# A change to a kernel

A Trainium2 kernel in raw Bass. Each change is traced through the code before it is run; then its result is given, and at the end why.

## The inputs

From the reference program:

~~~python
D_MODEL = 1024
BATCH = 1
SEQ = 512
DEPTH = 2
MLSTM_HEADS = 4
MLSTM_DH = 64
MLSTM_CHUNK = 64
CONV_K = 4
HGRN_HEADS = 4
HGRN_DK = 64
HGRN_DV = 64
HGRN_CHUNK = 32
SWA_Q_HEADS = 8
SWA_KV_HEADS = 2
SWA_DH = 64
WINDOW = 128
ROPE_THETA = 500000.0
ROT_DIM = SWA_DH // 4
D_FF = 4 * D_MODEL
PLE_DIM = 256
EPS = 1e-6
MLSTM_W = MLSTM_HEADS * MLSTM_DH
HGRN_KW = HGRN_HEADS * HGRN_DK
HGRN_VW = HGRN_HEADS * HGRN_DV
SWA_QW = SWA_Q_HEADS * SWA_DH
SWA_KVW = SWA_KV_HEADS * SWA_DH
MIX_W = MLSTM_W + HGRN_VW + SWA_QW
IN_SPLITS = (MLSTM_W, MLSTM_W, MLSTM_W, MLSTM_W, MLSTM_HEADS, MLSTM_HEADS,
             HGRN_KW, HGRN_KW, HGRN_VW, HGRN_VW, SWA_QW, SWA_KVW, SWA_KVW)
IN_W = 4 * MLSTM_W + 2 * MLSTM_HEADS + 2 * HGRN_KW + 2 * HGRN_VW + SWA_QW + 2 * SWA_KVW
N_MEM = 256
HEAD_DIM = 64
ROT_DIM_2 = HEAD_DIM // 4
NEG_INF = -1e30
N_MIXERS = 3
A_HEADS = D_MODEL // HEAD_DIM
A_WIDTH = A_HEADS * HEAD_DIM
A_PATTERNS = ((128, 1), (512, 4), (2048, 16))
A_BLOCK = 64
def setup_inputs(seed=0):
    out = dict(first_inputs(seed))
    for name, value in second_inputs(seed + 1).items():
        if name != "x":
            out[name + "_2"] = value
    return out
def setup_inputs(seed=0):
    import zlib
    import numpy as np
    out = dict(_drawn_inputs(seed))
    spreads = {}
    factors = {'mlstm_conv_b': 6.901,
     'mlstm_norm_g': 3.26,
     'hgrn_lb_logits': 8.0,
     'hgrn_norm_g': 3.203,
     'swa_q_norm_g': 8.0,
     'swa_k_norm_g': 8.0,
     'swa_sinks': 47.648,
     'ple_norm_g': 7.457,
     'ple_post_norm_g': 2.795,
     'b_lam_q1_2': 64.0,
     'b_lam_k1_2': 64.0,
     'b_lam_q2_2': 200.0,
     'b_lam_k2_2': 8.0,
     'b_sub_g_2': 15.405,
     'mix_pre_g_2': 2.777,
     'mix_post_g_2': 3.032,
     'mem_pre_g_2': 3.566,
     'mem_post_g_2': 3.25,
     'ffn_post_g_2': 3.587}
    for name, (base, spread) in spreads.items():
        noise = np.random.default_rng([zlib.crc32(name.encode()), seed]).standard_normal(out[name].shape)
        drawn = base * np.exp(spread * noise) if base else spread * noise
        out[name] = jnp.asarray(drawn.astype(out[name].dtype))
    for name, factor in factors.items():
        out[name] = (out[name] * factor).astype(out[name].dtype)
    return out
~~~

## The kernel

This version passes the check below. Parts that the changes do not touch are left out, as marked.

~~~python
from contextlib import ExitStack
import numpy as np
import concourse.bass as bass
from concourse import mybir
F32 = mybir.dt.float32
F32R = mybir.dt.float32r
I32 = mybir.dt.int32
U8 = mybir.dt.uint8
ALU = mybir.AluOpType
ACT = mybir.ActivationFunctionType
P = 128
S = 512
ST = S // P
# ... lines 14 to 21 left out
BIG = 1e30
KU = 8
RAW, SPLIT = 4, 2
H4, H8 = 256, 512
_O = dict(mq=0, mk=256, mv=512, mo=768, mi=1024, mf=1028, hq=1032, hf=1288, hi=1544, hg=1800,
          sq=2056, sk=2568, sv=2696)
def win_columns():
    r = lambda a, n: list(range(a, a + n))
    cols = r(_O["mq"], 256) + r(_O["mk"], 256) + r(_O["mo"], 256) + r(_O["hq"], 256)
    cols += r(_O["hf"], 256) + r(_O["hg"], 256) + r(_O["sq"], 512)
    cols += r(_O["sk"], 64) * 2 + r(_O["sk"] + 64, 64) * 2
    cols += r(_O["mv"], 256) + r(_O["hi"], 256) + r(_O["sv"], 128)
    cols += r(_O["mi"], 4) + [-1] * 28 + r(_O["mf"], 4) + [-1] * 92
    return cols
T_MQ, T_MK, T_MO, T_HQ, T_HF, T_HG, T_SQ, T_SK, T_MV, T_HI, T_SV, T_GATE = 0, 2, 4, 6, 8, 10, 12, 16, 18, 20, 22, 23
# ... lines 37 to 60 left out
def constants():
# ... lines 62 to 67 left out
    heads = np.zeros((12, 768), np.float32)
    heads[np.arange(768) // 64, np.arange(768)] = 1.0
# ... lines 70 to 74 left out
    band = np.where((k > q) & (k <= q + P), 0.0, -BIG).astype(np.float32)
    delta = np.arange(P)[:, None] - (np.arange(896)[None, :] - 384)
    count = (abs(delta) <= 64) * 1 + ((delta % 4 == 0) & (abs(delta) <= 256)) + ((delta % 16 == 0) & (abs(delta) <= 1024))
# ... lines 78 to 85 left out
    small = np.concatenate([np.eye(P, dtype=np.float32), rot, band, tri, halves, unit8], axis=1)
    return dict(c_small=small, c_heads=heads, c_dilated=dilated,
                c_level=np.ascontiguousarray(level.transpose(1, 0, 2)).reshape(P, 8 * P))
class Counts:
    def __init__(self, eng):
        self.eng, self.n, self.reg, self.per = eng, {}, None, {}
        self.unit = self.next = self.groups = self.squares = 0
        self.per_units = 0
    def count(self, sem, more=1):
        n = self.n[sem.name] = self.n.get(sem.name, 0) + more
        per = self.per.get(sem.name, 0) if self.reg is not None else 0
        return self.reg * per + n if per else n
    def by_unit(self, value, times=1):
        return self.reg * (self.per_units * times) + value if self.reg is not None else value
    def begun(self, value):
        return value > 0 or self.reg is not None
# ... lines 102 to 107 left out
    def pick(self, first, stride):
        return first if self.reg is None else self.reg * stride + first
class _Loop:
    def __init__(self, c, times, per, units):
        self.c, self.times, self.units = c, times, units
        self.per = {sem.name: n for sem, n in per.items()}
        self.fori = c.eng.Fori(0, times)
    def __enter__(self):
        c = self.c
        c.reg = self.fori.__enter__()
        c.per, c.per_units = self.per, self.units
    def __exit__(self, *a):
        self.fori.__exit__(*a)
        c = self.c
        c.reg = None
        for name, per in self.per.items():
            c.n[name] = c.n.get(name, 0) + (self.times - 1) * per
# ... lines 125 to 134 stand in the diff
        sem = lambda name: ctx.enter_context(nc.semaphore(name))
        top = [(nc.sbuf_base + 63) // 64 * 64]
        def place(name, shape, dt=F32, at=None):
            size = int(np.prod(shape[1:])) * (1 if dt == U8 else 4)
            if at is None:
                at, top[0] = top[0], top[0] + (size + 63) // 64 * 64
            return nc.alloc_sbuf_tensor_at(name, shape, dt, offset=at)
        def region(size):
            at, top[0] = top[0], top[0] + size
            return at
        KB = 1024
# ... lines 146 to 155 left out
        v = place("v", [P, ST, D], F32, at_v)
# ... lines 157 to 163 left out
        ident, rot, band, tri = (small[:, a:b] for a, b in ((0, 128), (128, 256), (256, 512), (512, 640)))
# ... lines 165 to 176 left out
        stat_n, stat_d, stat_s = der[:, 32:40], der[:, 40:48], der[:, 48:56]
        eps_big = der[:, 3:4]
        def in_a(name, shape, kb, dt=F32):
            return place(name, shape, dt, at_a + int(kb * KB))
        def in_b(name, shape, kb, dt=F32):
            return place(name, shape, dt, at_b + int(kb * KB))
        pos_i = in_a("pos_i", [P, S], 0, I32)
        ang = in_a("ang", [P, 3, S], 2)
        h_lp = in_a("h_lp", [P, 2, S], 0)
        h_ls = in_a("h_ls", [P, 2, S], 4)
        h_q = in_a("h_q", [P, 2, 2, S], 8)
        h_k = in_a("h_k", [P, 2, 2, S], 16)
        h_key = in_a("h_key", [P, 2, S], 24)
        h_neg = in_a("h_neg", [P, 2, S], 28)
        h_d = in_b("h_d", [P, 4, ST, P], 0)
        h_o1 = in_b("h_o1", [P, 4, 2, P], 8)
        h_o2 = in_b("h_o2", [P, 4, 2, 2 * P], 12)
        m_row = in_b("m_row", [P, 8, S], 0)
        m_end = in_b("m_end", [P, 2, S], 16)
        m_t = in_b("m_t", [P, 2, S], 20)
        m_w = in_b("m_w", [P, 2, S], 24)
        m_s = in_b("m_s", [P, 2, S], 28)
        m_col = in_a("m_col", [P, 16], 0)
        m_den = in_a("m_den", [P, 2, S], 1)
        m_rec = in_a("m_rec", [P, 2, S], 5)
        n_sq = in_a("n_sq", [P, 8, S], 0)
        n_row = in_a("n_row", [16, 2, S], 16)
# ... lines 204 to 210 stand in the diff
        SUM_BANK = 2
        loaded, x_loaded, stored = sem("loaded"), sem("x_loaded"), sem("stored")
        w_landed = [sem(f"w_landed{i}") for i in range(RAW)]
        w_hi_ready, w_lo_ready, unit_done, bank_free = sem("w_hi_ready"), sem("w_lo_ready"), sem("unit_done"), sem("bank_free")
        x_ready, a_hi_ready, a_ready = sem("x_ready"), sem("a_hi_ready"), sem("a_ready")
        h_hi_ready, h_ready = sem("h_hi_ready"), sem("h_ready")
        act_made, f_ready, y_zero = sem("act_made"), sem("f_ready"), sem("y_zero")
        sq_ready, sq_added, sum_ready, root_ready, recip_ready = (
            sem("sq_ready"), sem("sq_added"), sem("sum_ready"), sem("root_ready"), sem("recip_ready"))
        ple_landed, mem_first_landed, mem_landed, pos_landed, dil_landed = sem("ple_landed"), sem("mem_first_landed"), sem("mem_landed"), sem("pos_landed"), sem("dil_landed")
        met = {n: sem(f"met_{n}") for n in ("pe", "act", "dve", "pool")}
# ... lines 222 to 234 left out
        scores_ready, max_ready, exp_ready, norm_ready = sem("scores_ready"), sem("max_ready"), sem("exp_ready"), sem("norm_ready")
        transposed, probs_t_ready, out_ready, out_taken = sem("transposed"), sem("probs_t_ready"), sem("out_ready"), sem("out_taken")
        def col(name, layer=0, k=0):
            base, width = VCOL[name]
            return vec[:, base + layer * width + k:base + layer * width + k + 1]
        def operands(stack, layer):
            return (b_op, a_op) if stack == 1 and layer == 1 else (a_op, b_op)
        def f32(ap):
            return ap.bitcast(F32)
        def half(t, p, cols):
            return t[64 * p:64 * p + 64, cols]
        def qs(q):
            return slice(q * P, (q + 1) * P)
        def swa(layer):
            def scores(h, q, c):
# ... lines 250 to 263 stand in the diff
            return [(slice(0, S), v[:, kt, vc], prob_t[:, h % 2, kt, :], kt == 0, kt == n - 1) for kt in range(n)]
        def dilated():
# ... lines 266 to 275 stand in the diff
                return [(y[r, h, qs(q)], y[r, 8 + h, :])]
            return Attention(8, 2, 0.125, all_keys(ST), scores, None, None,
                             lambda h: [(slice(0, P), pv(h, slice(P * h, P * h + P), ST), o[:, h, :])])
        kv_y = y[:, 8:16, :].rearrange("p t (a s) -> p (t a) s", a=2)
        def cross_attention():
            def scores(h, q, c):
                return [(y[:, 2 * h + i, qs(q)], kv_y[:, 2 * h + i, :]) for i in range(2)]
            return Attention(4, 1, 0.0625, all_keys(2), scores, None, None,
                             lambda h: [(slice(0, P), pv(h, slice(P * t, P * t + P), 2), o[:, t, :])
                                        for t in (2 * h, 2 * h + 1)])
        block = ctx.enter_context(nc.Block())
        @block.sync
        def _(sp):
# ... lines 289 to 304 left out
            for n, kt in STREAM:
                if runs and runs[-1][1] == kt:
                    runs[-1][0] += n
                else:
                    runs.append([n, kt])
            for n, kt in runs:
                turns = n // RAW
                if c.unit == 0:
                    for j in range(RAW):
                        load_unit(j, kt * P)
                    turns -= 1
                if turns:
                    with c.loop(turns, {}, RAW):
                        for j in range(RAW):
                            load_unit(j, kt * P)
# ... lines 320 to 324 left out
        def _(pe):
            c = Counts(pe)
            mm = pe.matmul
            att = dict(n=0, t=0, o=0)
# ... lines 329 to 333 left out
            def unit(op, kt=8, cols=S, ready=None):
# ... lines 335 to 339 left out
                for k in range(kt):
                    if ready is not None:
                        pe.wait_ge(ready, c.count(ready))
                    ks = slice(k * P, (k + 1) * P)
                    for n, (w, t) in enumerate(((w_hi, hi), (w_hi, lo), (w_lo, hi))):
                        last = mm(bank[u % 2][:, 0:cols], w[:, u % SPLIT, ks], t[:, k, 0:cols],
                                  start=(k == 0 and n == 0), stop=(k == kt - 1 and n == 2))
                last.then_inc(unit_done, 1)
                c.unit += 1
            def sum_squares(cols=S):
                pe.wait_ge(sq_added, c.count(sq_added, 8))
                if c.groups > 0:
                    pe.wait_ge(root_ready, c.groups)
                c.groups += 1
                mm(bank[SUM_BANK][:, 0:cols], ones.broadcast_to([P, P]), sq_sum[:, 0:cols],
                   start=True, stop=True).then_inc(sum_ready, 1)
            def values(tiles):
                for t in tiles:
                    if att["t"] - 1 > 0:
                        pe.wait_ge(probs_t_ready, att["t"] - 1)
                    for tb in range(t.shape[-1] // P):
                        last = pe.transpose(bank[T_BANK[att["t"] % 2]][:, qs(tb)], t[:, qs(tb)], ident)
                    last.then_inc(transposed, 1)
                    att["t"] += 1
            def attention(a):
                def scores(g):
                    h, q = a.groups[g]
                    for comp in range(a.comps):
                        n = att["n"]
                        if n - 3 > 0:
                            pe.wait_ge(exp_ready, n - 3)
                        ops = a.scores(h, q, comp)
                        for i, (l, r) in enumerate(ops):
                            last = mm(bank[S_BANK[n % 4]][:, 0:r.shape[-1]], l, r,
                                      start=(i == 0), stop=(i == len(ops) - 1))
                        last.then_inc(scores_ready, 1)
                        att["n"] += 1
                def outputs(h, tiles):
                    if tiles > 0:
                        pe.wait_ge(probs_t_ready, tiles)
                    for rows, mms, _ in a.outputs(h):
                        if att["o"] - 1 > 0:
                            pe.wait_ge(out_taken, att["o"] - 1)
                        for cols, l, r, start, stop in mms:
# ... lines 384 to 397 stand in the diff
                    for i in range(len(a.key_tiles(q))):
# ... lines 399 to 407 stand in the diff
                    last = mm(bank[5][0:rows, :], window(j), n_sq[:, j, :], start=(j == 0), stop=(j == tiles - 1))
                last.then_inc(n_summed, 1)
                pe.wait_ge(n_recip_made, c.since(n_recip_made, 1))
                for j in range(tiles):
                    if j - 1 > 0:
                        pe.wait_ge(n_applied, c.since(n_applied, j - 1))
                    mm(bank[6 + j % 2][:, :], spread(j), n_row[0:rows, 1, :], start=True, stop=True).then_inc(n_spread, 1)
                c.add(n_squared, tiles)
                c.add(n_recip_made, 1)
                c.add(n_applied, tiles)
                meet()
            def head_norm64(tiles):
                head_norm(tiles, 2 * tiles, lambda j: halves[:, 10 - 2 * j:10 - 2 * j + 2 * tiles],
                          lambda j: heads_c[0:2 * tiles, qs(j)])
            def rope(tiles):
                for j, t in enumerate(tiles):
                    if j - 1 > 0:
                        pe.wait_ge(sin_taken, c.since(sin_taken, j - 1))
                    mm(bank[j % 2][:, :], rot, y[:, t, :], start=True, stop=True).then_inc(rotated, 1)
                c.add(sin_taken, len(tiles))
            def load(l):
                sum_squares(MEM)
                pe.wait_ge(lam_made, c.count(lam_made))
                mm(bank[3][:, 0:2], ones.broadcast_to([P, P]), lam_e, start=True, stop=True).then_inc(lam_summed, 1)
# ... lines 432 to 440 left out
            def mlstm():
                for tb in range(ST):
                    mm(bank[5][:, 4 * tb:4 * tb + 4], m_row[0:4, 3, qs(tb)], ident[0:4, 0:4], start=True, stop=True)
                for p in range(2):
                    last = mm(bank[6 + p][:, :], heads_c[0:4, qs(p)], m_row[0:4, 5, :], start=True, stop=True)
                last.then_inc(cols_made, 1)
                meet()
                blocks = [(h, j) for h in range(4) for j in range(ST)]
                def scores(n):
                    h, j = blocks[n]
                    r = slice(64 * (h % 2), 64 * (h % 2) + 64)
                    if j == 0:
                        if 4 * (h - 1) > 0:
                            pe.wait_ge(m_gap_made, c.since(m_gap_made, 4 * (h - 1)))
                        mm(bank[2 + h % 2][:, :], heads_c[0:4, 64 * h:64 * h + 1].broadcast_to([4, P]),
# ... lines 456 to 458 left out
                    mm(bank[n % 2][:, j * P:], y[r, T_MK + h // 2, qs(j)], y[r, T_MQ + h // 2, j * P:],
                       start=True, stop=True).then_inc(m_scored, 1)
                scores(0)
                for n, (h, j) in enumerate(blocks):
                    if n + 1 < len(blocks):
                        scores(n + 1)
                    pe.wait_ge(m_s_made, c.since(m_s_made, n + 1))
                    r = slice(64 * (h % 2), 64 * (h % 2) + 64)
                    w = m_s[:, n % 2, j * P:]
                    num, den = bank[6 - 2 * (h // 2)], bank[7 - 2 * (h // 2)]
                    mm(num[r, j * P:], v[:, j, 64 * h:64 * h + 64], w, start=(j == 0), stop=(j == 3))
                    mm(den[r, j * P:], ones.broadcast_to([P, 64]), w, start=(j == 0), stop=(j == 3)).then_inc(m_summed, 1)
# ... lines 471 to 473 left out
            def hgrn():
                meet()
                for lev in range(10):
                    if lev < 9:
                        pe.wait_ge(h_ops_made, c.since(h_ops_made, lev + 1))
                    for h in range(4):
                        n = 4 * lev + h
                        r = slice(64 * (h % 2), 64 * (h % 2) + 64)
# ... lines 482 to 487 left out
                        if lev == 7:
                            pairs = [(qs(0), qs(0), qs(1)), (qs(1), qs(2), qs(3))]
                        elif lev == 8:
                            late = slice(2 * P, 4 * P)
                            pairs = [(slice(0, 2 * P), qs(0), late), (late, qs(1), late)]
                        else:
                            pairs = [(qs(i), qs(i), qs(i)) for i in range(ST)]
                        for cols, ks, ls in pairs:
                            last = mm(bank[n % 4][:, cols], k_[:, ks], q_[:, ls], start=True, stop=True)
                        last.then_inc(h_scored, 1)
# ... lines 498 to 500 left out
                late = slice(2 * P, 4 * P)
                for h in range(4):
                    r = slice(64 * (h % 2), 64 * (h % 2) + 64)
                    vc = slice(256 + 64 * h, 320 + 64 * h)
                    terms = [(qs(i), i, h_d[:, h, i, :]) for i in range(ST)]
                    terms += [(qs(1), 0, h_o1[:, h, 0, :]), (qs(3), 2, h_o1[:, h, 1, :]),
                              (late, 0, h_o2[:, h, 0, :]), (late, 1, h_o2[:, h, 1, :])]
                    for i, (cols, kt, rhs) in enumerate(terms):
                        last = mm(bank[6 + h // 2][r, cols], v[:, kt, vc], rhs, start=(i == 0),
                                  stop=(i == len(terms) - 1), skip_group_check=True)
                last.then_inc(h_summed, 1)
                meet()
            def mix1(l):
                meet()
                values([y[:, t, :] for t in range(T_MV, T_SV + 1)])
# ... lines 516 to 542 left out
            def proj(l):
                h = operands(1, l)[1]
                pe.wait_ge(h_ready, c.count(h_ready, 2))
                for j in range(8):
                    unit(h, kt=2)
# ... lines 548 to 556 left out
            def mix2(l):
# ... lines 558 to 561 left out
                values([y[:, 16 + t, :] for t in range(8)])
# ... lines 563 to 565 left out
                if l == 1:
                    head_norm(8, 8, lambda j: unit8[:, 7 - j:15 - j], lambda j: ident[0:8, j:j + 1].broadcast_to([8, P]))
            def kv(l):
                h = operands(2, l)[1]
                unit(h, cols=MEM, ready=h_ready)
                for _ in range(3):
                    unit(h, cols=MEM)
                with c.loop(3, {}, 4):
                    for _ in range(4):
                        unit(h, cols=MEM)
# ... lines 576 to 581 left out
            def cross(l):
                meet()
                values([kv_y[:, 8 + t, :] for t in range(8)])
# ... lines 585 to 587 left out
            def ffn2(l):
# ... lines 589 to 591 left out
                def chunk(tiles):
# ... lines 593 to 595 left out
                    for _ in range(8):
                        unit(h, kt=tiles)
# ... lines 598 to 622 left out
        def _(act):
            c = Counts(act)
            f = act.activation
            att = dict(n=0, t=0, o=0, group=[], outs=[])
# ... lines 627 to 631 left out
            widths = [kt * P for n, kt in STREAM for _ in range(n)]
            def split_hi():
# ... lines 634 to 639 left out
                f(w_hi[:, u % SPLIT, 0:widths[u]], w_raw[:, u % RAW, 0:widths[u]], ACT.Copy).then_inc(w_hi_ready, 1)
                c.next += 1
            def step(work=None, before=None):
                split_hi()
                if before is not None:
                    before()
                if work is not None:
# ... lines 647 to 650 left out
            def square(src, cols=S):
# ... lines 652 to 654 left out
                f(sq[:, n % 2, 0:cols], src, ACT.Square).then_inc(sq_ready, 1)
                c.squares += 1
            def root_of_mean(cols=S):
                act.wait_ge(sum_ready, c.count(sum_ready))
                if c.groups > 0:
                    act.wait_ge(recip_ready, c.groups)
                c.groups += 1
                f(root[:, 0:cols], bank[SUM_BANK][:, 0:cols], ACT.Sqrt, bias=eps, scale=1.0 / D).then_inc(root_ready, 1)
            def round_x(dst, k, gain, wait=True):
                if wait:
                    act.wait_ge(x_ready, c.count(x_ready))
                f(dst[0][:, k, :], x[:, k, :], ACT.Copy, scale=gain).then_inc(a_hi_ready, 1)
                square(x[:, k, :])
            def values(n, tok=ST):
                for i in range(n):
                    act.wait_ge(transposed, c.count(transposed))
                    f(v[:, 0:tok, qs(i)], bank[T_BANK[att["t"] % 2]][:, 0:tok * P].rearrange("p (a b) -> p a b", a=tok),
                      ACT.Copy).then_inc(probs_t_ready, 1)
                    att["t"] += 1
            def attention(a):
                def exps(g):
                    h, q = a.groups[g]
                    nk = P * len(a.key_tiles(q))
                    for comp in range(a.comps):
                        n = att["n"]
                        s = n % 8
                        act.wait_ge(max_ready, c.count(max_ready))
                        if n >= 4:
                            if att["group"][n - 4] + 1 > 0:
                                act.wait_ge(transposed, att["group"][n - 4] + 1)
                        last = f(prob[:, n % 4, 0:nk], bank[S_BANK[n % 4]][:, 0:nk], ACT.Exp, bias=stat_n[:, s:s + 1],
                                 scale=a.scale, accum_out=stat_d[:, s:s + 1])
# ... lines 687 to 700 stand in the diff
                    nk = len(a.key_tiles(q))
                    f(prob_t[:, h % 2, 0:nk, qs(q)],
                      bank[T_BANK[att["t"] % 2]][:, 0:nk * P].rearrange("p (a b) -> p a b", a=nk),
                      ACT.Copy).then_inc(probs_t_ready, 1)
                    att["t"] += 1
# ... lines 706 to 711 stand in the diff
                        act.wait_ge(n_clamped, c.since(n_clamped, j + 1))
                    f(n_sq[:, j, :], src(j), ACT.Square, scale=scale).then_inc(n_squared, 1)
                c.add(n_clamped, tiles if clamped else 0)
                act.wait_ge(n_summed, c.count(n_summed))
                f(n_row[0:rows, 0, :], bank[5][0:rows, :], ACT.Sqrt, bias=(eps if bias is None else bias)[0:rows, :],
                  scale=1.0 / width).then_inc(n_root_made, 1)
                meet()
            def load(l):
                act.wait_ge(loaded, 64)
                act.wait_ge(mem_first_landed, 16)
                act.wait_ge(lam_made, c.count(lam_made))
# ... lines 723 to 726 left out
                f(lam_e, bank[3][:, 0:2], ACT.Exp).then_inc(lam_exp, 1)
                f(lb[:, 2:4], lb[:, 0:2], ACT.Sigmoid)
                f(one_lb[:, 2:4], lb[:, 0:2], ACT.Sigmoid, scale=-1.0)
                act.drain()
                f(lb[:, 0:2], lb[:, 0:2], ACT.Copy, scale=0.0).then_inc(lam_exp, 1)
# ... lines 732 to 749 left out
            def tables():
                act.wait_ge(angles_made, c.count(angles_made))
                f(sin_t[:, :], ang[:, 0, :], ACT.Sin)
                f(cos_t[:, :], ang[:, 2, :], ACT.Sin, bias=half_pi, scale=-1.0)
            def mlstm():
                act.wait_ge(cols_made, c.count(cols_made))
                f(m_col[:, :], bank[5][:, 0:16], ACT.Copy)
                for p in range(2):
                    f(m_end[:, p, :], bank[6 + p][:, :], ACT.Copy)
                meet()
                for n in range(16):
# ... lines 761 to 764 left out
                    f(m_w[:, n % 2, j * P:], m_t[:, n % 2, j * P:], ACT.Exp, scale=-1.0).then_inc(m_w_made, 1)
# ... lines 766 to 768 left out
                for p in range(2):
                    f(m_den[:, p, :], bank[7 - 2 * p][:, :], ACT.Abs).then_inc(m_den_made, 1)
                meet()
            def hgrn():
# ... lines 773 to 785 left out
                for p in range(2):
                    f(o[:, 2 + p, :], bank[6 + p][:, :], ACT.Copy)
                meet()
            def mix1(l):
# ... lines 790 to 792 left out
                values(5)
# ... lines 794 to 798 left out
                f(h_neg[:, :, :], y[:, T_HF:T_HF + 2, :], ACT.Sigmoid, scale=-1.0)
# ... lines 800 to 815 left out
            def round_o(stack, l):
                h = operands(stack, l)[1]
                for k in range(DT):
                    f(h[0][:, k, :], o[:, k, :], ACT.Copy).then_inc(h_hi_ready, 1)
# ... lines 820 to 824 left out
            def ffn1(l):
                a, h = operands(1, l)
                def chunk(first=False, last=False):
# ... lines 828 to 833 left out
                    for k in range(8):
                        step((lambda u: round_x(a, k, col("ple_g", l, k))) if last else None)
# ... lines 836 to 838 left out
                chunk(last=True)
            def proj(l):
                h = operands(1, l)[1]
                act.wait_ge(ple_landed, c.count(ple_landed, 16))
                for k in range(2):
                    f(h[0][:, k, :], ple[:, k, :], ACT.Copy).then_inc(h_hi_ready, 1)
# ... lines 845 to 872 left out
            def post(l, name):
                root_of_mean()
                for k in range(8):
                    if name is not None:
                        round_x(a_op, k, col(name[0], name[1], k))
            def mix2(l):
# ... lines 879 to 882 left out
                values(8)
# ... lines 884 to 888 left out
            def kv(l):
                h = operands(2, l)[1]
                act.wait_ge(mem_landed, c.count(mem_landed, 16))
                for k in range(DT):
                    f(h[0][:, k, 0:MEM], mem[:, k, :], ACT.Copy, scale=col("mem_kv", l, k)).then_inc(h_hi_ready, 1)
# ... lines 894 to 903 left out
            def cross(l):
                meet()
                values(8, 2)
# ... lines 907 to 909 left out
            def ffn2(l):
                h = operands(2, l)[1]
                root_of_mean()
                def chunk(tiles, last=False):
                    for j in range(tiles):
# ... lines 915 to 917 left out
                        def hidden(u):
                            act.wait_ge(f_ready, c.count(f_ready))
                            f(h[0][:, j, :], y[:, 20 + j % 2, :], ACT.Copy).then_inc(h_hi_ready, 1)
                        step(silu)
                        step(hidden)
                    for k in range(8):
# ... lines 924 to 926 left out
                        step(squares if last else None)
                with c.loop(2, {f_ready: 8}, 24):
                    chunk(8)
                chunk(6, last=True)
# ... lines 931 to 949 left out
        def _(dve):
            c = Counts(dve)
            tt, ts, stt = dve.tensor_tensor, dve.tensor_scalar, dve.scalar_tensor_tensor
            att = dict(n=0, o=0)
            widths = [kt * P for n, kt in STREAM for _ in range(n)]
# ... lines 955 to 959 left out
            def split_lo():
# ... lines 961 to 964 left out
                w = slice(0, widths[u])
                tt(w_lo[:, u % SPLIT, w], w_raw[:, u % RAW, w], f32(w_hi[:, u % SPLIT, w]), ALU.subtract).then_inc(w_lo_ready, 1)
                c.next += 1
            def step(work):
# ... lines 969 to 971 left out
                work(u, bank[u % 2])
                c.unit += 1
            def recip(dst, cols=S):
                dve.wait_ge(root_ready, c.count(root_ready))
                dve.reciprocal(dst[:, 0:cols], root[:, 0:cols]).then_inc(recip_ready, 1)
                dve.drain()
            def lo_x(dst, k, gain):
                dve.wait_ge(a_hi_ready, c.count(a_hi_ready))
                stt(dst[1][:, k, :], x[:, k, :], gain, f32(dst[0][:, k, :]), ALU.mult, ALU.subtract).then_inc(a_ready, 1)
# ... lines 981 to 985 left out
            def attention(a):
                def maxima(g):
                    h, q = a.groups[g]
                    nk = P * len(a.key_tiles(q))
                    for _ in range(a.comps):
                        n = att["n"]
                        b, s = bank[S_BANK[n % 4]][:, 0:nk], stat_n[:, n % 8:n % 8 + 1]
                        dve.wait_ge(scores_ready, c.count(scores_ready))
                        if a.mask is not None:
                            dve.tensor_tensor_reduce(out=b, in0=b, in1=a.mask(q), scale=1.0, scalar=-3e38,
# ... lines 996 to 999 left out
                        if a.sink is not None:
                            l, hh = a.sink(h)
                            ts(s, s, -a.scale, neg_sink[:, 8 * l + hh:8 * l + hh + 1], ALU.mult, ALU.min).then_inc(max_ready, 1)
                        else:
                            ts(s, s, -a.scale, None, ALU.mult).then_inc(max_ready, 1)
                        att["n"] += 1
                def normalise(g):
                    h, q = a.groups[g]
                    nk = P * len(a.key_tiles(q))
                    dve.wait_ge(exp_ready, c.count(exp_ready, a.comps))
                    ns = [n0 + g * a.comps + i for i in range(a.comps)]
                    for n in ns:
                        d = stat_d[:, n % 8:n % 8 + 1]
                        if a.sink is not None:
# ... lines 1014 to 1019 stand in the diff
                        ts(p0, p0, d0, None, ALU.mult).then_inc(norm_ready, 1)
                    else:
                        p1, d1 = prob[:, ns[1] % 4, 0:nk], stat_d[:, ns[1] % 8:ns[1] % 8 + 1]
                        ts(p1, p1, d1, lam, ALU.mult, ALU.mult)
                        dve.drain()
                        stt(p0, p0, d0, p1, ALU.mult, ALU.subtract).then_inc(norm_ready, 1)
                def take(h):
                    for rows, _, dst in a.outputs(h):
# ... lines 1028 to 1033 stand in the diff
                    maxima(g)
                for g, (h, q) in enumerate(a.groups):
# ... lines 1036 to 1044 stand in the diff
                dve.drain().then_inc(n_recip_made, 1)
                for j in range(tiles):
                    dve.wait_ge(n_spread, c.count(n_spread))
                    apply(j, bank[6 + j % 2])
                meet()
            def rope(tiles):
                for j, t in enumerate(tiles):
                    dve.wait_ge(rotated, c.since(rotated, j + 1))
                    tt(r_t[:, j % 2, :], bank[j % 2][:, :], sin_t[:, :], ALU.mult).then_inc(sin_taken, 1)
                    dve.drain()
                    dve.wait_ge(cos_taken, c.since(cos_taken, j + 1))
                    tt(y[:, t, :], y[:, t, :], r_t[:, j % 2, :], ALU.add)
                c.add(rotated, len(tiles))
                c.add(cos_taken, len(tiles))
            def load(l):
# ... lines 1060 to 1069 left out
                ts(neg_sink, vec[:, b:b + 16], -1.0, None, ALU.mult)
# ... lines 1071 to 1074 left out
                ts(lam, lam_e[:, 0:1], lam_e[:, 1:2], float(0.8 - 0.6 * np.exp(-0.3)), ALU.subtract, ALU.add)
# ... lines 1076 to 1091 left out
            def tables():
# ... lines 1093 to 1096 left out
                ts(r, t, col("inv_freq"), None, ALU.mult)
                dve.drain()
                ts(t, r, float(1 / _TWO_PI), MAGIC, ALU.mult, ALU.add)
                dve.drain()
                ts(t, t, MAGIC, None, ALU.subtract)
# ... lines 1102 to 1105 left out
                ts(r, r, 3.1415925, -3.1415925, ALU.min, ALU.max)
# ... lines 1107 to 1109 left out
            def gates_first(l):
                g = y[32:36, T_GATE, :]
                b = VCOL["f_b"][0] + l
                ts(m_row[0:4, 0, :], g, vec[32:36, b:b + 1], None, ALU.add)
                dve.drain()
                ts(m_row[0:4, 1, :], m_row[0:4, 0, :], 0.0, None, ALU.min)
# ... lines 1116 to 1118 left out
            def gates_second():
# ... lines 1120 to 1131 left out
                ts(row(5), row(5), -1.0, 88.0, ALU.mult, ALU.min)
                dve.drain().then_inc(gates_made, 1)
            def conv(l, t):
                w = lambda j: col("conv_w", l, 4 * j + t)
                u, acc = y[:, T_MQ + t, :], o[:, t, :]
                ts(acc, u, w(3), col("conv_b", l, t), ALU.mult, ALU.add)
                for back in (1, 2, 3):
                    dve.drain()
                    last = stt(acc[:, back:], u[:, :S - back], w(3 - back), acc[:, back:], ALU.mult, ALU.add)
                last.then_inc(conv_made, 1)
            def mlstm():
                meet()
                def gap(n):
# ... lines 1145 to 1148 left out
                    ts(m_t[:, n % 2, j * P:], bank[2 + h % 2][:, j * P:], m_col[:, 4 * j + h:4 * j + h + 1], 0.0,
                       ALU.subtract, ALU.max).then_inc(m_gap_made, 1)
                gap(0)
                for n in range(16):
# ... lines 1153 to 1158 left out
                    stt(m_s[:, n % 2, j * P:], bank[n % 2][:, j * P:], 0.125, m_w[:, n % 2, j * P:],
# ... lines 1160 to 1164 left out
                for p in range(2):
# ... lines 1166 to 1170 left out
                    tt(o[:, p, :], bank[6 - 2 * p][:, :], m_rec[:, p, :], ALU.mult)
                meet()
            def hgrn(l):
                for t in range(2):
                    k = 2 * l + t
                    ts(h_key[:, t, :], h_neg[:, t, :], one_lb[:, k:k + 1], None, ALU.mult)
                    ts(y[:, T_HF + t, :], y[:, T_HF + t, :], one_lb[:, k:k + 1], lb[:, k:k + 1], ALU.mult, ALU.add)
                dve.drain()
                last = ts(y[:, T_HF:T_HF + 2, :], y[:, T_HF:T_HF + 2, :], 2.0 ** -63, None, ALU.max)
                last.then_inc(h_f_made, 1)
                meet()
                def take(lev):
                    for h in range(4):
                        n = 4 * lev + h
                        dve.wait_ge(h_scored, c.since(h_scored, n + 1))
                        b = bank[n % 4]
                        if lev == 7:
                            last = dve.tensor_copy(h_o1[:, h, :, :], b[:, 0:2 * P].rearrange("p (a b) -> p a b", a=2))
                        elif lev == 8:
                            last = dve.tensor_copy(h_o2[:, h, :, :], b[:, :].rearrange("p (a b) -> p a b", a=2))
                        else:
                            m = level[:, min(lev, 7), :].unsqueeze(1).broadcast_to([P, ST, P])
                            last = dve.copy_predicated(h_d[:, h, :, :], m, b[:, :].rearrange("p (a b) -> p a b", a=ST))
                        last.then_inc(h_taken, 1)
                for lev in range(10):
# ... lines 1196 to 1210 left out
                    if lev:
                        take(lev - 1)
                take(9)
# ... lines 1214 to 1247 left out
            def add_to_x(k, final):
                def work(u, b):
                    tt(x[:, k, :], x[:, k, :], b[:, :], ALU.add).then_inc(bank_free, 1)
                    if final is not None:
# ... lines 1252 to 1259 left out
            def ffn1(l):
                a, h = operands(1, l)
                def chunk(last=False):
# ... lines 1263 to 1267 left out
                    for k in range(8):
                        step(add_to_x(k, (a, col("ple_g", l, k)) if last else None))
# ... lines 1270 to 1273 left out
                chunk(last=True)
# ... lines 1275 to 1303 left out
            def post(name, l, gain):
                recip(r_post)
                for k in range(8):
# ... lines 1307 to 1309 left out
                    if k and gain is not None:
                        lo_x(a_op, k - 1, col(gain[0], gain[1], k - 1))
                if gain is not None:
# ... lines 1313 to 1318 left out
            def mix2(l):
# ... lines 1320 to 1327 left out
                if l == 1:
                    cut = 1.8446743e19
                    for j in range(8):
                        ts(n_sq[:, j, :], o[:, j, :], cut, -cut, ALU.min, ALU.max).then_inc(n_clamped, 1)
                    dve.wait_ge(n_root_made, c.count(n_root_made))
                    dve.reciprocal(n_row[0:8, 1, :], n_row[0:8, 0, :])
                    scale = 2.0 ** -32 * (1.0 - float(0.8 - 0.6 * np.exp(-0.3)))
                    ts(e_sq[0:8, 0, :], bank[5][0:8, :], 2.0 ** 64, scale, ALU.is_lt, ALU.mult)
# ... lines 1336 to 1338 left out
                    for j in range(8):
                        dve.wait_ge(n_spread, c.count(n_spread))
                        stt(o[:, j, :], bank[6 + j % 2][:, :], col("sub_g"), o[:, j, :], ALU.mult, ALU.mult).then_inc(n_applied, 1)
# ... lines 1342 to 1406 left out
        def _(pool):
# ... lines 1408 to 1413 left out
            def add_squares(cols=S):
                for k in range(8):
                    n = c.squares
                    pool.wait_ge(sq_ready, c.count(sq_ready))
                    s = sq[:, n % 2, 0:cols]
                    if k == 0:
                        if c.groups > 0:
                            pool.wait_ge(sum_ready, c.groups)
                        pool.tensor_copy(sq_sum[:, 0:cols], s).then_inc(sq_added, 1)
                    else:
                        pool.tensor_tensor(sq_sum[:, 0:cols], sq_sum[:, 0:cols], s, ALU.add).then_inc(sq_added, 1)
                    pool.drain()
                    c.squares += 1
                c.groups += 1
            def rope(tiles):
                for j, t in enumerate(tiles):
# ... lines 1430 to 1436 left out
            def mix1(l):
# ... lines 1438 to 1442 left out
                for n in range(16):
                    j = n % 4
                    pool.wait_ge(m_w_made, c.count(m_w_made))
                    w = m_w[:, n % 2, qs(j)]
# ... lines 1447 to 1460 left out
            def mix2(l):
                meet()
                if l == 0:
                    positions("positions_2")
                    meet()
                    pool.dma_start(dil[:, :], dram["c_dilated"]).then_inc(dil_landed, 16)
# ... lines 1467 to 1508 left out
def units(w, kt=KU):
# ... lines 1510 to 1514 left out
def pack_weights(i):
    out = []
    cols = np.array(win_columns())
# ... lines 1518 to 1535 left out
def pack_vectors(i):
    cols = np.array(win_columns())
# ... lines 1538 to 1577 left out
~~~

## The check

Each version is built for the chip and then run in the instruction-level simulator with its race detector on. The run must end, and the outputs must be finite and agree with the reference within bounds. A version can fail by a data race, a semaphore race, a deadlock, NaN or inf, wrong values, a read of memory that it has not written, or a refusal by the build. The simulator fills memory that was never written with NaN and refuses most reads of bytes that still belong to an earlier tile.

## Change 1, to the kernel above

~~~diff
--- before.py
+++ after.py
@@ -125,10 +125,16 @@
         c.unit += (self.times - 1) * self.units
         c.next += (self.times - 1) * self.units
 class Attention:
-    def __init__(self, heads, comps, scale, key_tiles, scores, mask, sink, outputs):
+    def __init__(self, heads, comps, scale, key_tiles, scores, mask, sink, outputs, values=None, first_tile=0):
         self.heads, self.comps, self.scale = heads, comps, scale
         self.key_tiles, self.scores, self.mask, self.sink, self.outputs = key_tiles, scores, mask, sink, outputs
         self.groups = [(h, q) for h in range(heads) for q in range(ST)]
+        self.values, self.first_tile = values, first_tile
+    def tile(self, g):
+        return g + (max(0, (g - 2) // 8) if self.values else 0)
+    def turned(self, g):
+        h, q = self.groups[g]
+        return h // 2 - 1 if self.values and h and h % 2 == 0 and q == 1 else None
 def build(nc, dram, out):
     ctx = ExitStack()
     with ctx:
@@ -204,7 +210,9 @@
         e_sq = in_a("e_sq", [P, 2, S], 24)
         prob = in_b("prob", [P, 4, S], 0)
         prob_t = in_b("prob_t", [P, 2, ST, S], 8)
+        prob_g = in_b("prob_g", [P, 8, S], 8)
         dil = in_b("dil", [P, 896], 24)
+        o_tok = in_a("o_tok", [P, 8, S], 0)
         r_t = in_a("r_t", [P, 2, S], 20)
         bank = [ctx.enter_context(nc.psum_tensor(f"bank{i}", [P, S], F32)) for i in range(8)]
         S_BANK, T_BANK, O_BANK = (0, 1, 2, 5), (3, 4), (6, 7)
@@ -250,14 +258,9 @@
                 ks = slice(max(q - 1, 0) * P, (q + 1) * P)
                 r = slice(64 * (h % 2), 64 * (h % 2) + 64)
                 return [(y[r, T_SQ + h // 2, qs(q)], y[r, T_SK + h // 4, ks])]
-            def outputs(h):
-                r = slice(64 * (h % 2), 64 * (h % 2) + 64)
-                vc = slice(512 + 64 * (h // 4), 576 + 64 * (h // 4))
-                mm = [(qs(q), v[:, kt, vc], prob_t[:, h % 2, i, qs(q)], i == 0, i == len(kts(q)) - 1)
-                      for q in range(ST) for i, kt in enumerate(kts(q))]
-                return [(r, mm, o[r, 4 + h // 2, :])]
             kts = lambda q: [q - 1, q] if q else [0]
-            return Attention(8, 1, 0.125, kts, scores, lambda q: band if q else band[:, P:], lambda h: (layer, h), outputs)
+            return Attention(8, 1, 0.125, kts, scores, lambda q: band if q else band[:, P:], lambda h: (layer, h), None,
+                             lambda h: slice(512 + 64 * (h // 4), 576 + 64 * (h // 4)), 4)
         def all_keys(n):
             return lambda q: list(range(n))
         def pv(h, vc, n):
@@ -266,10 +269,8 @@
             def scores(h, q, c):
                 r = slice(64 * (h % 2), 64 * (h % 2) + 64)
                 return [(y[r, h // 2, qs(q)], y[r, 8 + h // 2, :])]
-            def outputs(h):
-                r = slice(64 * (h % 2), 64 * (h % 2) + 64)
-                return [(r, pv(h, slice(64 * h, 64 * h + 64), ST), o[r, h // 2, :])]
-            return Attention(16, 1, 0.125, all_keys(ST), scores, lambda q: dil[:, 384 - P * q:896 - P * q], None, outputs)
+            return Attention(16, 1, 0.125, all_keys(ST), scores, lambda q: dil[:, 384 - P * q:896 - P * q], None, None,
+                             lambda h: slice(64 * h, 64 * h + 64))
         def differential():
             def scores(h, q, c):
                 r = slice(64 * c, 64 * c + 64)
@@ -384,14 +385,36 @@
                             last = mm(bank[O_BANK[att["o"] % 2]][rows, cols], l, r, start=start, stop=stop)
                         last.then_inc(out_ready, 1)
                         att["o"] += 1
-                n0, t0 = att["n"], att["t"]
+                def product(g):
+                    h, q = a.groups[g]
+                    pe.wait_ge(probs_t_ready, t0 + a.tile(g) + 1)
+                    if g >= 2:
+                        pe.wait_ge(out_taken, o0 + g - 1)
+                    dst = bank[O_BANK[g % 2]][:, 0:64]
+                    kts = a.key_tiles(q)
+                    for i, kt in enumerate(kts):
+                        last = mm(dst, prob_g[:, g % 8, qs(i)], v[:, kt, a.values(h)],
+                                  start=(i == 0), stop=(i == len(kts) - 1))
+                    last.then_inc(out_ready, 1)
+                    att["o"] += 1
+                def turn(p):
+                    pe.wait_ge(out_taken, o0 + 8 * p + 8)
+                    pe.wait_ge(probs_t_ready, att["t"] - 1)
+                    for q in range(ST):
+                        last = pe.transpose(bank[T_BANK[att["t"] % 2]][:, qs(q)], o_tok[:, p, qs(q)], ident)
+                    last.then_inc(transposed, 1)
+                    att["t"] += 1
+                n0, t0, o0 = att["n"], att["t"], att["o"]
                 ahead = 4 // a.comps - 1
                 for g in range(ahead):
                     scores(g)
                 for g, (h, q) in enumerate(a.groups):
                     if g + ahead < len(a.groups):
                         scores(g + ahead)
-                    pe.wait_ge(norm_ready, c.count(norm_ready))
+                    if a.values:
+                        pe.wait_ge(exp_ready, n0 + g + 1)
+                    else:
+                        pe.wait_ge(norm_ready, c.count(norm_ready))
                     if att["t"] - 1 > 0:
                         pe.wait_ge(probs_t_ready, att["t"] - 1)
                     pr = prob[:, (n0 + g * a.comps) % 4, :]
@@ -399,9 +422,18 @@
                         last = pe.transpose(bank[T_BANK[att["t"] % 2]][:, qs(i)], pr[:, qs(i)], ident)
                     last.then_inc(transposed, 1)
                     att["t"] += 1
-                    if q == 0 and h > 0:
+                    if a.values:
+                        if g > 0:
+                            product(g - 1)
+                        if a.turned(g) is not None:
+                            turn(a.turned(g))
+                    elif q == 0 and h > 0:
                         outputs(h - 1, t0 + g)
-                outputs(a.heads - 1, att["t"])
+                if a.values:
+                    product(g)
+                    turn(a.heads // 2 - 1)
+                else:
+                    outputs(a.heads - 1, att["t"])
             def head_norm(tiles, rows, window, spread):
                 pe.wait_ge(n_squared, c.since(n_squared, tiles))
                 for j in range(tiles):
@@ -687,14 +719,27 @@
                         if a.sink is not None:
                             last = f(stat_s[:, s:s + 1], col("sinks", *a.sink(h)), ACT.Exp, bias=stat_n[:, s:s + 1])
                         last.then_inc(exp_ready, 1)
-                        att["group"].append(att["t0"] + g)
+                        att["group"].append(t0 + a.tile(g))
                         att["n"] += 1
-                att["t0"] = att["t"]
+                def turn(p):
+                    act.wait_ge(transposed, c.count(transposed))
+                    f(o[:, a.first_tile + p, :], bank[T_BANK[att["t"] % 2]][:, :], ACT.Copy).then_inc(probs_t_ready, 1)
+                    att["t"] += 1
+                t0, o0 = att["t"], att["o"]
                 exps(0)
                 for g, (h, q) in enumerate(a.groups):
                     if g + 1 < len(a.groups):
                         exps(g + 1)
                     act.wait_ge(transposed, c.count(transposed))
+                    if a.values:
+                        if g >= 8:
+                            act.wait_ge(out_ready, o0 + g - 7)
+                        nk = P * len(a.key_tiles(q))
+                        f(prob_g[:, g % 8, 0:nk], bank[T_BANK[att["t"] % 2]][:, 0:nk], ACT.Copy).then_inc(probs_t_ready, 1)
+                        att["t"] += 1
+                        if a.turned(g) is not None:
+                            turn(a.turned(g))
+                        continue
                     if q == 0 and len(att["outs"]) >= 2:
                         if att["outs"][-2] > 0:
                             act.wait_ge(out_ready, att["outs"][-2])
@@ -706,6 +751,9 @@
                     if q == ST - 1:
                         att["o"] += len(a.outputs(h))
                         att["outs"].append(att["o"])
+                if a.values:
+                    turn(a.heads // 2 - 1)
+                    att["o"] += len(a.groups)
             def head_norm(tiles, rows, src, scale=1.0, width=64, bias=None, clamped=False):
                 for j in range(tiles):
                     if clamped:
@@ -1014,6 +1062,8 @@
                             tt(d, d, stat_s[:, n % 8:n % 8 + 1], ALU.add)
                             dve.drain()
                         dve.reciprocal(d, d)
+                    if a.values:
+                        return
                     dve.drain()
                     p0, d0 = prob[:, ns[0] % 4, 0:nk], stat_d[:, ns[0] % 8:ns[0] % 8 + 1]
                     if a.comps == 1:
@@ -1028,6 +1078,13 @@
                         dve.wait_ge(out_ready, c.count(out_ready))
                         dve.tensor_copy(dst, bank[O_BANK[att["o"] % 2]][rows, :]).then_inc(out_taken, 1)
                         att["o"] += 1
+                def take_group(g):
+                    h, q = a.groups[g]
+                    n, cols = n0 + g, slice(P * q + 64 * (h % 2), P * q + 64 * (h % 2) + 64)
+                    dve.wait_ge(out_ready, c.count(out_ready))
+                    ts(o_tok[:, h // 2, cols], bank[O_BANK[g % 2]][:, 0:64], stat_d[:, n % 8:n % 8 + 1], None,
+                       ALU.mult).then_inc(out_taken, 1)
+                    att["o"] += 1
                 n0 = att["n"]
                 ahead = 2 // a.comps
                 for g in range(ahead):
@@ -1036,9 +1093,17 @@
                     normalise(g)
                     if g + ahead < len(a.groups):
                         maxima(g + ahead)
-                    if q == 1 and h > 0:
+                    if a.values:
+                        if g > 1:
+                            take_group(g - 2)
+                    elif q == 1 and h > 0:
                         take(h - 1)
-                take(a.heads - 1)
+                if a.values:
+                    dve.drain()
+                    take_group(g - 1)
+                    take_group(g)
+                else:
+                    take(a.heads - 1)
             def head_norm(tiles, rows, apply):
                 dve.wait_ge(n_root_made, c.count(n_root_made))
                 dve.reciprocal(n_row[0:rows, 1, :], n_row[0:rows, 0, :])
~~~

### Trace

1. Hunks in order.
- `Attention`: adds `values`, `first_tile`, `tile(g)`, `turned(g)`.
- SBUF: `prob_g` [P,8,S] at B+8 KiB (aliases `prob_t`), `o_tok` [P,8,S] at A+0.
- `swa`, `dilated`: `outputs` becomes None; `values` column slices; `first_tile` 4 for swa.
- PE: `product(g)` into `O_BANK[g % 2][:, 0:64]`, `turn(p)` into `T_BANK`; waits on `exp_ready` in place of `norm_ready`.
- ACT: `turn`, a copy into `prob_g`, `att["group"]` from `a.tile(g)`.
- DVE: `normalise` returns after the reciprocal; `take_group` writes `o_tok`, reads `stat_d`.

2. Space. `prob_g` is 8·512·4 = 16384 bytes, B+8 to B+24 KiB, the extent of `prob_t` ([P,2,4,512]); `dil` starts at 24. `o_tok` covers A+0 to A+16 KiB, as `n_sq` does. Nothing grows. Whether `v` or an operand stack lies in that range is in lines left out.

3. Do the tile numbers agree with the order of transposes? `turned(g)` fires at h even, h>0, q=1: for swa g = 9, 17, 25, giving p = 0, 1, 2. The turn follows group g's own tile. `tile(9)` = 9+7//8 = 9; turn 0 is tile 10; `tile(10)` = 10+1 = 11; `tile(17)` = 18, turn 19, `tile(18)` = 20; `tile(31)` = 34; turn 3 is tile 35. PE and ACT both advance `att["t"]` in this order, and ACT consumes one `transposed` per tile. The numbering is consistent.

4. `prob` slots. ACT `exps(n)` waits `transposed >= group[n-4]+1` = t0+tile(n-4)+1, so the transpose of group n-4 is finished before slot n%4 is rewritten. PE waits `exp_ready >= n0+g+1` before reading; comps is 1. With a sink the increment sits on the later sink activation, the producer form of the unchanged lines. DVE no longer touches `prob` in this mode.

5. T banks. PE waits `probs_t_ready >= att["t"]-1` before tile t: the copy of tile t-2, the same bank, is done. `turn` has the same wait; at g=9 tile 10 needs 9 copies, covering tile 8. ACT's `turn` reads all 512 columns, and the four transposes write qs(0..3). No stale columns are read.

6. `prob_g`. Product g waits `probs_t_ready >= t0+tile(g)+1`, the copy of its tile. ACT rewrites slot g%8 after `out_ready >= o0+g-7`, i.e. product g-8 finished: g=8 needs o0+1. ACT's `o0` needs `att["o"]` to match PE: it adds `len(a.groups)`, PE adds one per product. swa at q=0 writes nk=128 and reads `qs(0)` only. Shapes: lhsT [128 keys,128 queries], rhs `v[:, kt, 64 cols]`, output [128,64], both fp32 in SBUF. The first writes of an attention follow a `meet`.

7. O banks. Product g waits `out_taken >= o0+g-1`, take g-2 done, same bank; g=2 needs o0+1. For g=0,1 earlier users are separated by a `meet` in the printed `mix1`, `mix2` flow; the exact sequence is left out. `take_group(g)` waits one more `out_ready`. Each group opens with `start=True`, so the written-bits are fresh.

8. `o_tok`. Pair p holds groups 8p to 8p+7; columns 128q+64(h%2) cover all 512 once. `turn(p)` waits `out_taken >= o0+8p+8`. The transpose of [tokens, 128 features] gives head h%2 on rows 64(h%2), the old layout `o[r, first_tile + h//2, :]`. swa uses p 0..3 into o tiles 4..7, dilated p 0..7 into 0..7. Each p is written once.

9. Deadlock? PE at g=9: `turn(0)` needs take 7. DVE issues take 7 in its trip 9, after `normalise(9)` (exps 9, issued in ACT trip 8) and `maxima(11)` (scores 11, issued in PE trip 8). Take 7 needs product 7, issued in PE trip 8. All precede. PE trip g, `product(g-1)` needs take g-3, DVE trip g-1: exps g-1, scores g+1 (PE trip g-2), product g-3. Available. ACT trip 9: `exps(10)` needs maxima 10 (DVE trip 8), then waits for tiles 9 and 10. ACT trip 10, `exps(11)` needs maxima 11, issued before take 7. Tail: `product(31)` needs take 29 (DVE trip 31), turn 3 needs takes 30, 31, which follow. No cycle.

10. `stat_d` across engines. ACT `exps(n+8)` overwrites slot n%8 through `accum_out`, after `max_ready` for n+8. DVE issues `maxima(n+8)` in trip n+6; `take_group(n)` is in trip n+2. Is the read finished? ACT trip n+7 also waits only later for `out_ready`, but `exps(n+8)` waits `transposed` of group n+4, PE trip n+4, which follows `product(n+2)` in trip n+3 with its wait `out_taken >= o0+n+1`, take n. The chain closes it. `stat_s[n]`, read in `normalise(n)` before take n and followed by a drain, is covered likewise.

11. `stat_d` on DVE itself. `dve.reciprocal(d, d)` of group g was followed by `dve.drain()`; the early `return` skips that drain. The reader is `take_group(g)` in trip g+2, using `d` as a pointer scalar. The Trainium skill, "VectorE: DVE Perf Modes", states that a same-engine read of a [P,1] statistic is stale without a semaphore or an intervening op, so queue order alone is not claimed. What lies between? For swa, `normalise(g+1)` holds a `dve.drain()` after the sink add, issued after reciprocal g: closed. For dilated the sink is None, so `normalise` has no drain. Between reciprocal g and take g stand `maxima(g+2)`, `maxima(g+3)` and `maxima(g+4)`, as far as those groups exist; lines 996 to 999 between the reduce that writes `s` and the `ts(s, s, ...)` that reads it are left out. A second route lies in printed lines: `maxima(g+2)` follows reciprocal g and increments `max_ready`; exps g+2 waits on it; `normalise(g+2)` waits `exp_ready` before take g. DVE thus waits, through ACT, on the completion of a later DVE instruction, with several datapath ops in between.

12. The tail of step 11, dilated, 64 groups. `maxima` stops after trip 61 (`maxima(63)`). Take 60 (trip 62): reciprocal 60 precedes `maxima(62)`, closed as above. Take 61 (trip 63): reciprocal 61 precedes `maxima(63)`, whose `max_ready` gates exps 63, awaited by `normalise(63)`. Takes 62 and 63 come after the explicit `dve.drain()`. Every read of `d` has an ordering, and the drain sits exactly where the `maxima` route ends.

13. Removed waits. PE skips `norm_ready` and DVE skips its increment, so `c.count(norm_ready)` stays aligned for the differential and cross attentions. ACT's `att["outs"]` is not appended in values mode; `outs[-2]` in a later attention is an older, smaller count, already met, and within that attention the entries are absolute and correct because `att["o"]` was advanced. The reuse of `prob_t` bytes after `prob_g` crosses a `meet`.

14. Values. Probabilities are exp(scale·(s−max)) ≤ 1, unnormalised; the product is scaled per query partition by 1/denominator, sink included. Each row has an unmasked key or the sink term, so the denominator is at least 1 under the unchanged maximum. The result is mathematically the same in fp32. The `ts` has one PSUM tensor input and an SBUF pointer scalar, which is legal.

15. Weighing. Counts, banks, slots and layout close on printed lines. The riskiest new access is the read of `stat_d` in `take_group` without the old drain; it is closed by the `max_ready`/`exp_ready` chain after `maxima(g+2)` and by the `dve.drain()` before the last two takes. Remaining doubt concerns the placement of `o_tok` against unprinted regions. The forecast is a pass.

Verdict before the run: it passes the check (chance of passing: 77 in 100).

### Result

The version passed the check.

## Why change 1 passed

A near version failed with a data race:

~~~text
PsumBankConflict: PSUM bank conflict (core 0): DVE READ(bank6) and the earlier PE WRITE(bank6) both use PSUM bank 6, partitions 0-31, and nothing orders them: the earlier instruction is PE instruction #873 and engine DVE is only synchronized with PE instructions through #868.
Prior Instruction I-1219 :  PE Matmult out=[dt.float32@bank6_set+128:[[512, 128], [1, 64]]] in=[dt.float32@v_59_set+1536:[[4096, 128], [1, 64]], dt.float32@prob_g_99_set+640:[[4096, 128], [1, 128]]] start_tensor_calc=False stop_tensor_calc=True tile_size=(128, 128) tile_position=(0, 0)  update:S[out_ready]++1
[cut]
~~~

From that version to this one:

~~~diff
--- before.py
+++ after.py
@@ -389,7 +389,7 @@
                     h, q = a.groups[g]
                     pe.wait_ge(probs_t_ready, t0 + a.tile(g) + 1)
-                    if h % 2 == 0 and q == 0 and h >= 4:
-                        pe.wait_ge(out_taken, o0 + g - 8)
-                    dst = bank[O_BANK[h // 2 % 2]][:, P * q + 64 * (h % 2):P * q + 64 * (h % 2) + 64]
+                    if g >= 2:
+                        pe.wait_ge(out_taken, o0 + g - 1)
+                    dst = bank[O_BANK[g % 2]][:, 0:64]
                     kts = a.key_tiles(q)
                     for i, kt in enumerate(kts):
@@ -1083,5 +1083,5 @@
                     n, cols = n0 + g, slice(P * q + 64 * (h % 2), P * q + 64 * (h % 2) + 64)
                     dve.wait_ge(out_ready, c.count(out_ready))
-                    ts(o_tok[:, h // 2, cols], bank[O_BANK[h // 2 % 2]][:, cols], stat_d[:, n % 8:n % 8 + 1], None,
+                    ts(o_tok[:, h // 2, cols], bank[O_BANK[g % 2]][:, 0:64], stat_d[:, n % 8:n % 8 + 1], None,
                        ALU.mult).then_inc(out_taken, 1)
                     att["o"] += 1
~~~

The weakest place is the output bank, which PE writes in `product` and DVE reads in `take_group`. The Trainium skill, "PSUM — Partial Sum Buffer", gives the rule: two engines on the same bank and quadrant collide even at disjoint columns, so the guard goes by bank, not by address. The message applies the same rule.

Here group g uses `O_BANK[g % 2]`. Take g waits on `out_ready` for product g. The next write to that bank is product g+2, behind `pe.wait_ge(out_taken, o0 + g - 1)`, which for g+2 is o0+g+1, so take g has finished.

The near version put eight groups side by side in `O_BANK[h // 2 % 2]` and waited on `out_taken` only under `h % 2 == 0 and q == 0 and h >= 4`. Take g then read bank 6 while product g+1 could write other columns of it. The message's write, `bank6_set+128` with 64 columns, is h even, q=1. `prob_g_99_set+640` is slot 1, `qs(1)`, and `v_59_set+1536` is key tile 1, column 512. With `stop_tensor_calc=True` key tile 1 is the last one, which holds for swa at q=1 and not for dilated, so this is swa; bank 6 then leaves h=0, group 1. The DVE read is take 0, which waited only for product 0: #868 is product 0, and one score matmul, two transposes and the two matmuls of product 1 lead to #873.

The trace in hindsight. Step 7 decided it, with the `out_taken` wait guarding reuse of the same bank. It did not state that disjoint columns would still collide. Step 14 goes past the printed lines in "the denominator is at least 1": the bias is the `min` of −scale·max and `neg_sink`, for swa alone, and the operators of the mask reduce (lines 996 to 999) and the making of `dil` from `count` are left out, so that bound was asserted, not shown; nothing printed makes it false. Steps 2, 6, 7 and 13 rested on left-out `meet` placement and regions; the pass settles these, including `o_tok` placement, for the checker. The `stat_d` ordering of steps 11 and 12 passed the race detector; on the chip it is not run.

To carry over. When a change makes PE write small outputs that DVE drains group by group, check that each PE write to a PSUM bank waits for the last read of that bank, whatever columns the two touch.
